# A change to a kernel

A Trainium2 kernel in Tile. Each change is traced through the code before it is run; then its result is given, and at the end why.

## The inputs

From the reference program:

~~~python
D_MODEL = 1024
BATCH = 1
SEQ = 256
DEPTH = 2
N_A_LAYERS = DEPTH // 2
N_B_LAYERS = DEPTH - N_A_LAYERS
N_DENSE = (DEPTH + 1) // 2
N_MOE = DEPTH // 2
CONV_K = 31
N_HEADS = 16
HEAD_DIM = D_MODEL // N_HEADS
MOBA_BLOCK = 256
MOBA_TOPK = 3
Q_CHUNK = 32
D_FF = ((8 * D_MODEL // 3 + 255) // 256) * 256
N_EXPERTS = 8
TOP_K_EXPERTS = 2
D_FF_EXPERT = 7 * D_MODEL // 2
ALPHA = (2.0 * DEPTH) ** 0.25
BETA = (8.0 * DEPTH) ** -0.25
LN_EPS = 1e-5
NEG_INF = -1e30
ADA_INIT = 0.5
kernel_name = "yoco_conformer_moba_deepnorm_moe"
_drawn_inputs = setup_inputs
def setup_inputs(seed: int = 0) -> dict:
    key = jax.random.key(seed)
    ks = jax.random.split(key, 32)
    D = D_MODEL
    def nrm(k, shape, std):
        return jax.random.normal(k, shape, dtype=jnp.float32) * std
    return {
        "x": nrm(ks[0], (BATCH, SEQ, D), 1.0),
        "c": nrm(ks[1], (BATCH, D), 1.0),
        "ada_w": nrm(ks[2], (DEPTH, D, 6 * D), ADA_INIT * D ** -0.5),
        "ada_b": nrm(ks[3], (DEPTH, 6 * D), 0.01),
        "ln_g": 1.0 + nrm(ks[4], (DEPTH, 2, D), 0.05),
        "ln_b": nrm(ks[5], (DEPTH, 2, D), 0.01),
        "conv_in_w": nrm(ks[6], (N_A_LAYERS, D, 2 * D), D ** -0.5),
        "conv_in_b": nrm(ks[7], (N_A_LAYERS, 2 * D), 0.01),
        "conv_dw_w": nrm(ks[8], (N_A_LAYERS, CONV_K, D), CONV_K ** -0.5),
        "conv_dw_b": nrm(ks[9], (N_A_LAYERS, D), 0.01),
        "conv_norm_g": 1.0 + nrm(ks[10], (N_A_LAYERS, D), 0.05),
        "conv_norm_b": nrm(ks[11], (N_A_LAYERS, D), 0.01),
        "conv_out_w": nrm(ks[12], (N_A_LAYERS, D, D), BETA * D ** -0.5),
        "conv_out_b": nrm(ks[13], (N_A_LAYERS, D), 0.01),
        "kv_ada_w": nrm(ks[14], (D, 2 * D), ADA_INIT * D ** -0.5),
        "kv_ada_b": nrm(ks[15], (2 * D,), 0.01),
        "w_kv": nrm(ks[16], (D, 2 * D), D ** -0.5),
        "w_q": nrm(ks[17], (N_B_LAYERS, D, D), D ** -0.5),
        "w_o": nrm(ks[18], (N_B_LAYERS, D, D), BETA * D ** -0.5),
        "ffn_w13": nrm(ks[19], (N_DENSE, D, 2 * D_FF), D ** -0.5),
        "ffn_w2": nrm(ks[20], (N_DENSE, D_FF, D), BETA * D_FF ** -0.5),
        "router_w": nrm(ks[21], (N_MOE, D, N_EXPERTS), D ** -0.5),
        "router_b": nrm(ks[22], (N_MOE, N_EXPERTS), 0.01),
        "moe_w13": nrm(ks[23], (N_MOE, N_EXPERTS, D, 2 * D_FF_EXPERT), D ** -0.5),
        "moe_w2": nrm(ks[24], (N_MOE, N_EXPERTS, D_FF_EXPERT, D), BETA * D_FF_EXPERT ** -0.5),
    }
def setup_inputs(seed=0):
    import zlib
    import numpy as np
    out = dict(_drawn_inputs(seed))
    spreads = {}
    factors = {'ada_b': 3.382,
     'conv_in_b': 5.185,
     'conv_dw_b': 4.795,
     'conv_norm_g': 2.732,
     'conv_norm_b': 20.804,
     'conv_out_b': 3.24,
     'kv_ada_b': 5.922,
     'router_b': 3.058}
    for name, (base, spread) in spreads.items():
        noise = np.random.default_rng([zlib.crc32(name.encode()), seed]).standard_normal(out[name].shape)
        drawn = base * np.exp(spread * noise) if base else spread * noise
        out[name] = jnp.asarray(drawn.astype(out[name].dtype))
    for name, factor in factors.items():
        out[name] = (out[name] * factor).astype(out[name].dtype)
    return out
~~~

## The kernel

This version passes the check below. Parts that the changes do not touch are left out, as marked.

~~~python
import math
from contextlib import ExitStack
import numpy as np
import concourse.bass as bass
import concourse.tile as tile
from concourse import mybir
from concourse.masks import make_identity
from concourse._compat import with_exitstack
F32 = mybir.dt.float32
F32R = mybir.dt.float32r
I32 = mybir.dt.int32
U32 = mybir.dt.uint32
AF = mybir.ActivationFunctionType
ALU = mybir.AluOpType
AX = mybir.AxisListType
P = 128
D = 1024
KB = D // P
S = 256
NT = S // P
CK = 31
H = 16
DH = 64
FF = 2816
NE = 8
FE = 3584
CAP = 128
ALPHA = (2.0 * 2) ** 0.25
EPS = 1e-5
SLOPES = [2.0 ** (-8.0 * (h + 1) / H) for h in range(H)]
MASKED = 2.56e32
_INS = ["x", "c", "ada_w", "ada_b", "ln_g", "ln_b", "conv_in_w", "conv_in_b", "conv_dw_w", "conv_dw_b",
        "conv_norm_g", "conv_norm_b", "conv_out_w", "conv_out_b", "kv_ada_w", "kv_ada_b", "w_kv", "w_q",
        "w_o", "ffn_w13", "ffn_w2", "router_w", "router_b", "moe_w13", "moe_w2"]
CONV_VECTOR = (((0, 0, CK), (2, 0, CK)), ((4, 0, CK), (5, 14, CK), (7, 24, CK)))
LN_ADD = ((1, 1),)
CONV_POOL = ((1, 0, CK), (3, 0, CK), (5, 0, 14))
CONV_TENSOR = ((6, 0, CK), (7, 0, 24))
@with_exitstack
def build(ctx: ExitStack, tc: tile.TileContext, a: dict, dbg: dict | None = None):
    nc = tc.nc
    cpool = ctx.enter_context(tc.tile_pool(name="cpool", bufs=1))
    wraw = ctx.enter_context(tc.tile_pool(name="wraw", bufs=6))
    wsp = ctx.enter_context(tc.tile_pool(name="wsp", bufs=3))
    act = ctx.enter_context(tc.tile_pool(name="act", bufs=1))
    tmp = ctx.enter_context(tc.tile_pool(name="tmp", bufs=2))
    small = ctx.enter_context(tc.tile_pool(name="small", bufs=2))
    psum = ctx.enter_context(tc.tile_pool(name="psum", bufs=4, space=bass.MemoryType.PSUM))
    def dump(name, ap):
        if dbg is not None and name in dbg:
            nc.sync.dma_start(dbg[name], ap)
    def after(*ins):
        stack = ExitStack()
        for i in ins:
            stack.enter_context(tc.issue_after(i.ins))
        return stack
    def mmps(name):
        return psum.tile([P, 512], F32, tag="mm", name=name, bufs=3)
    def accps(name):
        return psum.tile([P, 512], F32, tag="acc", name=name)
    def sideps(name):
        return psum.tile([P, 512], F32, tag="side", name=name, bufs=1)
    crows = small.tile([KB, P], F32, tag="crows", name="crows", bufs=1)
    nc.sync.dma_start(crows[:], a["c"][0].rearrange("(k p) -> k p", p=P))
    dwrows = tmp.tile([124, 2, P], F32, tag="g32", name="dwrows")
    nc.scalar.dma_start(dwrows[:], a["conv_dw_w"][0].rearrange("j (k p) -> (j k) p", p=P)
                        .rearrange("(u r) p -> r u p", u=2))
    ident = cpool.tile([P, P], F32, name="ident")
    make_identity(nc, ident)
    ones = cpool.tile([P, P], F32, name="ones")
    nc.gpsimd.memset(ones[:], 1.0)
    ps = mmps("ps_c")
    nc.tensor.transpose(ps[:, :KB], crows[:], ident[:KB, :KB])
    cact = cpool.tile([P, KB], F32, name="cact")
    nc.scalar.activation(cact[:], ps[:, :KB], AF.Sigmoid)
    nc.vector.tensor_tensor(cact[:], cact[:], ps[:, :KB], op=ALU.mult)
    crep = cpool.tile([P, KB, 32], F32, name="crep")
    nc.vector.tensor_copy(crep[:], cact[:, :, None].to_broadcast([P, KB, 32]))
    rows = tmp.tile([104, P], F32, tag="h32", name="rows")
    off = 0
    for nm, n in (("conv_in_b", 16), ("conv_dw_b", 8), ("conv_norm_g", 8), ("conv_norm_b", 8), ("ln_g", 32),
                  ("ln_b", 32)):
        ap = a[nm]
        dims = " ".join(f"d{i}" for i in range(len(ap.shape)))
        nc.scalar.dma_start(rows[off:off + n, :], ap.rearrange(f"{dims} -> ({dims})").rearrange("(k p) -> k p", p=P))
        off += n
    dwT = cpool.tile([P, CK * KB], F32, name="dwT")
    ps = mmps("ps_dw")
    for u in range(2):
        nc.tensor.transpose(ps[:, u * 124:(u + 1) * 124], dwrows[:, u, :], ident[:124, :124])
    nc.vector.tensor_copy(dwT[:], ps[:, :248])
    C_IN_B, C_DW_B, C_NG, C_NB, C_LNG, C_LNB = 0, 16, 24, 32, 40, 72
    xtm = act.tile([P, NT, D], F32, tag="xtm", name="xtm")
    def columns():
        cols = cpool.tile([P, 104], F32, name="cols")
        ps = mmps("ps_cols")
        nc.tensor.transpose(ps[:, :104], rows[:], ident[:104, :104])
        nc.vector.tensor_copy(cols[:], ps[:, :104])
        return cols
    spare = {"cout1": ("ab", 2), "cout2": ("ab", 2), "cout3": ("big0", 1), "e2_0_256": ("cd", 4), "eu0_1024_0": ("cd", 4), "eu0_1024_1": ("xtm", 1)}
    def load(src, shape, name, parts=1):
        if name in spare:
            tag, bufs = spare.pop(name)
            t = act.tile([P] + list(shape), F32, tag=tag, name=name, bufs=bufs)
        else:
            t = wraw.tile([P] + list(shape), F32, tag="raw", name=name)
        n = shape[0] // parts
        for i in range(parts):
            last_load[:] = [nc.sync.dma_start(t[:, i * n:(i + 1) * n], src[:, i * n:(i + 1) * n])]
        return t
    last_load = []
    last_split, last_mm, last_norm, last_gt = [], [], [], []
    def split(raw, shape, name, spare=False, parts=1, gates=(), sub=None):
        if spare:
            hi, lo = [act.tile([P] + list(shape), F32R, tag="cd", name=f"{name}_{u}", bufs=4) for u in "hl"]
        else:
            hi = wsp.tile([P] + list(shape), F32R, tag="whi", name=name + "_h")
            lo = wsp.tile([P] + list(shape), F32R, tag="wlo", name=name + "_l")
        n = shape[0] // parts
        for i in range(parts):
            ks = slice(i * n, (i + 1) * n)
            with after(*(gates[i] if gates else ())):
                ia = nc.scalar.activation(hi[:, ks], raw[:, ks], AF.Copy)
                iv = (sub or nc.vector).tensor_tensor(lo[:, ks], raw[:, ks], hi[:, ks].bitcast(F32), op=ALU.subtract)
        last_split[:] = [ia, iv]
        return hi, lo
    def wtile(src, shape, name, spare=False, parts=1, gates=()):
        return split(load(src, shape, name, 1 if gates else parts), shape, name, spare, parts, gates)
    def mm3(out, l, r, start, stop):
        (lh, ll), (rh, rl) = l, r
        nc.tensor.matmul(out, lh, rh, start=start, stop=False)
        nc.tensor.matmul(out, ll, rh, start=False, stop=False)
        return nc.tensor.matmul(out, lh, rl, start=False, stop=stop)
    class Ada:
        def __init__(self, w, b, name):
            self.w, self.b, self.name, self.k, self.raw, self.sum = w, b, name, [0, 0], {}, {}
            self.ps = sideps(name + "_ps")
        def fetch(self, h, n=KB // 2):
            for q in range(self.k[h], min(KB // 2, self.k[h] + n)):
                if (h, q) not in self.raw:
                    self.raw[h, q] = load(self.w[q * 2 * P:(q + 1) * 2 * P, h * D:(h + 1) * D]
                                          .rearrange("(j p) n -> p j n", p=P), [2, D], f"{self.name}_w{h}{q}",
                                              2 if (self.name, h, q) == ("e00", 0, 3) else 1)
        def step(self, h, n=KB // 2):
            self.fetch(h, n)
            for q in range(self.k[h], min(KB // 2, self.k[h] + n)):
                raw = self.raw.pop((h, q))
                for j in range(2):
                    for g in range(4):
                        nc.tensor.matmul(self.ps[32 * g:32 * g + 32, h * 256:(h + 1) * 256], crep[:, 2 * q + j, :],
                                         raw[:, j, g * 256:(g + 1) * 256], start=(q == 0 and j == 0),
                                         stop=(q == KB // 2 - 1 and j == 1))
            self.k[h] = min(KB // 2, self.k[h] + n)
        def vstep(self, h, n=KB // 2):
            self.fetch(h, n)
            for q in range(self.k[h], min(KB // 2, self.k[h] + n)):
                raw = self.raw.pop((h, q))
                for j in range(2):
                    w, c = raw[:, j, :], cact[:, 2 * q + j:2 * q + j + 1]
                    if h not in self.sum:
                        self.sum[h] = tmp.tile([P, D], F32, tag="gm", name=f"{self.name}_s{h}"), q
                        nc.vector.tensor_scalar(self.sum[h][0][:], w, c, None, op0=ALU.mult)
                    else:
                        s = self.sum[h][0]
                        nc.vector.scalar_tensor_tensor(s[:], w, c, s[:], op0=ALU.mult, op1=ALU.add)
            self.k[h] = min(KB // 2, self.k[h] + n)
        def done(self, h):
            self.step(h)
            if h in self.sum:
                s, q = self.sum.pop(h)
                for g in range(4):
                    nc.tensor.matmul(self.ps[32 * g:32 * g + 32, h * 256:(h + 1) * 256], ones[:, :32],
                                     s[:, g * 256:(g + 1) * 256], start=(q == 0), stop=True)
            bias = tmp.tile([P, 256], F32, tag="adab", name=f"{self.name}_b{h}", bufs=2)
            nc.sync.dma_start(bias[:], self.b[h * D:(h + 1) * D].rearrange("(g n) -> g n", g=4)[:, None, :]
                              .to_broadcast([4, 32, 256]))
            e = small.tile([P, 256], F32, tag="adae", name=f"{self.name}_e{h}", bufs=2)
            nc.vector.tensor_tensor(e[:], self.ps[:, h * 256:(h + 1) * 256], bias[:], op=ALU.add)
            return e
    def ada_cols(e, name):
        c = small.tile([P, KB], F32, tag="adac", name=name + "_c", bufs=9)
        ps = mmps(name + "_tr")
        for m in range(2):
            nc.tensor.transpose(ps[:, m * P:(m + 1) * P], e[:, m * P:(m + 1) * P], ident[:])
        nc.vector.tensor_copy(c[:].rearrange("p (g m) -> p g m", g=4),
                              ps[:, :2 * P].rearrange("p (m g r) -> p g m r", m=2, g=4)[:, :, :, 0])
        return c
    def row_parts(e, name, bank=mmps):
        for g in range(4):
            ps = bank(f"{name}_ps{g}")
            gs = slice(32 * g, 32 * g + 1)
            nc.tensor.matmul(ps[:, :256], ones[gs, :], e[gs, :], start=True, stop=True)
            yield slice(g * 256, (g + 1) * 256), ps[:, :256]
    def gate_row(e, name, bank=mmps):
        r = act.tile([P, D], F32, tag="grow", name=name, bufs=1)
        for sl, ps in row_parts(e, name, bank):
            nc.scalar.activation(r[:, sl], ps, AF.Copy, bias=1.0)
        return r
    def row_bcast(src, name, tag="row", bufs=2):
        r = act.tile([P, D], F32, tag=tag, name=name, bufs=bufs)
        nc.sync.dma_start(r[:], src[None, :].to_broadcast([P, D]))
        return r
    def affine(sc, sh, ln, name):
        A = small.tile([P, KB], F32, tag="affA", name=name + "_A", bufs=4)
        B = small.tile([P, KB], F32, tag="affB", name=name + "_B", bufs=4)
        if ln is None:
            nc.vector.tensor_scalar(A[:], sc, 1.0, None, op0=ALU.add)
            nc.vector.tensor_copy(B[:], sh)
        else:
            g = cols[:, C_LNG + 8 * ln:C_LNG + 8 * ln + 8]
            b = cols[:, C_LNB + 8 * ln:C_LNB + 8 * ln + 8]
# ... lines 212 to 215 left out
    def pair8(name, tag, shape=(KB, S)):
        n = {"ab": 2, "cd": 4}[tag]
        return [act.tile([P] + list(shape), F32R, tag=tag, name=f"{name}_{u}", bufs=n) for u in "hl"]
    def to_dmajor(src, name):
        pss = [accps(f"{name}_tr{q}") for q in range(KB // 2)]
        for t in range(NT):
            for q in range(KB // 2):
                for j in range(2):
                    k = 2 * q + j
                    tr = nc.tensor.transpose(pss[q][:, j * S + t * P:j * S + (t + 1) * P],
                                             src[:, t, k * P:(k + 1) * P], ident[:])
        last_mm[:] = [tr]
        return pss
    def modulate(pss, aff, name, tag):
        (A, B), (hh, hl) = aff, pair8(name, tag)
        for q, ps in enumerate(pss):
            h32 = tmp.tile([P, 2, S], F32, tag="h32", name=f"{name}_f{q}")
            ks = slice(2 * q, 2 * q + 2)
            for j in range(2):
                k = 2 * q + j
                la = nc.scalar.activation(h32[:, j, :], ps[:, j * S:(j + 1) * S], AF.Identity,
                                          scale=A[:, k:k + 1], bias=B[:, k:k + 1])
            nc.vector.tensor_copy(hh[:, ks, :], h32[:])
            lv = nc.vector.tensor_tensor(hl[:, ks, :], h32[:], hh[:, ks, :].bitcast(F32), op=ALU.subtract)
        return (hh, hl), (la, lv)
    def rstd_of(var, name, n=1, out=None):
        w = small.tile([P, 3, n], F32, tag=f"lnw{n}", name=name + "_w")
        v, t, r = w[:, 0], w[:, 1], w[:, 2]
        nc.vector.tensor_scalar(v, var, EPS, None, op0=ALU.add)
        nc.vector.tensor_scalar(t.bitcast(I32), v.bitcast(I32), 1, None, op0=ALU.arith_shift_right)
        nc.vector.tensor_scalar(r.bitcast(I32), t.bitcast(I32), -1, 0x5F3759DF, op0=ALU.mult, op1=ALU.add)
        nc.vector.tensor_scalar(v, v, -0.5, None, op0=ALU.mult)
        for i in range(3):
            if n == 1:
                nc.vector.scalar_tensor_tensor(t, r, v, r, op0=ALU.mult, op1=ALU.mult)
            else:
                nc.vector.tensor_tensor(t, r, r, op=ALU.mult)
                nc.vector.tensor_tensor(t, t, v, op=ALU.mult)
            to = r if out is None or i < 2 else out
            nc.vector.scalar_tensor_tensor(to, t, 1.5, r, op0=ALU.add, op1=ALU.mult)
        return to
    def post_ln(acc, G, XB, name):
        xhat = act.tile([P, NT, D], F32, tag="big0", name=name)
        for t in range(NT):
            st = small.tile([P, 2, 6], F32, tag="bnst", name=f"{name}_st{t}")
            for n in range(2):
                sl = slice(n * 512, (n + 1) * 512)
                nc.vector.tensor_tensor(xhat[:, t, sl], acc[t][n][:], G[:, sl], op=ALU.mult)
                (nc.vector if (t, n) in LN_ADD else nc.gpsimd).tensor_tensor(xhat[:, t, sl], xhat[:, t, sl],
                                                                            XB[:, t, sl], op=ALU.add)
                nc.vector.bn_stats(st[:, n, :], xhat[:, t, sl])
            mv = small.tile([P, 2], F32, tag="bnmv", name=f"{name}_mv{t}")
            nc.vector.bn_aggr(mv[:], st[:])
            r = rstd_of(mv[:, 1:2], f"{name}_{t}")
            h = D if t == NT - 1 else 0
            nmr = small.tile([P, 1], F32, tag="bnnm", name=f"{name}_nm{t}")
            if h < D:
                nc.vector.scalar_tensor_tensor(nmr[:], mv[:, 0:1], -1.0, r, op0=ALU.mult, op1=ALU.mult)
                nc.scalar.activation(xhat[:, t, h:], xhat[:, t, h:], AF.Identity, scale=r, bias=nmr[:])
            if h > 0:
                last_norm[:] = [nc.vector.tensor_scalar(xhat[:, t, :h], xhat[:, t, :h], mv[:, 0:1], r,
                                                        op0=ALU.subtract, op1=ALU.mult)]
        return xhat
    def ln_rows(ln):
        l, i = divmod(ln, 2)
        return row_bcast(a["ln_g"][l, i], f"lng{ln}"), row_bcast(a["ln_b"][l, i], f"lnb{ln}")
    def next_xb(xhat, rows, name):
        xb = act.tile([P, NT, D], F32, tag="xtm", name=name)
# ... lines 284 to 294 left out
    def rows_tm(acc, tiles, nrows):
        for t in range(NT):
            ts = slice(t * P, (t + 1) * P)
            for n in range(2):
                cs = slice(n * 512, (n + 1) * 512)
                for r0, (gh, gl, b0), (wh, wl) in tiles:
                    for j in range(2):
                        last_mm[:] = [mm3(acc[t][n][:], (gh[:, b0 + j, ts], gl[:, b0 + j, ts]), (wh[:, j, cs], wl[:, j, cs]),
                            r0 + j * P == 0, r0 + j * P == nrows - P)]
    def row_tile(w, r0, name, spare=False):
        return wtile(w[r0:r0 + 2 * P, :].rearrange("(k p) n -> p k n", p=P), [2, D], f"{name}{r0}", spare)
    def proj_tm(hT, w, name, behind=()):
        acc = [[accps(f"{name}_a{t}{n}") for n in range(2)] for t in range(NT)]
        tiles = [(q * 2 * P, (hT[0], hT[1], 2 * q), w[q] if isinstance(w, list) else row_tile(w, q * 2 * P, name))
                 for q in range(KB // 2)]
        for i, part in enumerate((tiles[:1], tiles[1:2], tiles[2:])):
            with after(*behind[i:i + 1]):
                rows_tm(acc, part, D)
        return acc
    def coltile(w, c0, width, q, name, parts=1, gates=()):
        if f"{name}_{q}" in early:
            return early.pop(f"{name}_{q}")
        n = 2048 // width
        return wtile(w[q * n * P:(q + 1) * n * P, c0:c0 + width].rearrange("(k p) n -> p k n", p=P), [n, width],
                     f"{name}_{q}", parts=parts, gates=gates)
    early = {}
    def colchunk(w, c0, width, name, lead=(), parts=1):
        return list(lead) + [coltile(w, c0, width, q, name, parts) for q in range(len(lead), KB * width // 2048)]
    def dmajor(ps, tiles, hT):
        k0 = 0
        for wh, wl in tiles:
            n = wh.shape[1]
            for f in range(2 * len(ps)):
                out = ps[f // 2][:, f % 2 * S:(f % 2 + 1) * S]
                fs = slice(f * P, (f + 1) * P)
                for k in range(n):
                    mm3(out, (wh[:, k, fs], wl[:, k, fs]), (hT[0][:, k0 + k, :], hT[1][:, k0 + k, :]),
                        k0 + k == 0 and f % 2 == 0, k0 + k == KB - 1 and f % 2 == 1)
            k0 += n
    aw, ab = a["ada_w"], a["ada_b"]
    def ada_group(l, g, name):
        return Ada(aw[l, :, g * 2048:(g + 1) * 2048], ab[l, g * 2048:(g + 1) * 2048], name)
    dgs = {}
    def tap_w(i, j):
        return dwT[:, j * KB + i:j * KB + i + 1]
    def conv_diag(i, u):
        dgs[i, u] = act.tile([P, 16, P], F32, tag="cd", name=f"dg{i}_{u}", bufs=4)
        for j in range(16 * u, min(dict((b, e) for b, _, e in CONV_TENSOR)[i], 16 * u + 16)):
            nc.scalar.activation(dgs[i, u][:, j % 16, :], ident[:], AF.Copy, scale=tap_w(i, j))
    for i, u in ((CONV_TENSOR[0][0], 0), (CONV_TENSOR[0][0], 1), (CONV_TENSOR[1][0], 0)):
        conv_diag(i, u)
    e00 = ada_group(0, 0, "e00")
    e00.step(1)
    e00.step(0, 1)
    nc.sync.dma_start(xtm[:], a["x"][0].rearrange("(t p) d -> p t d", p=P))
    cols = columns()
    xps = to_dmajor(xtm, "x")
    c00c = ada_cols(e00.done(1), "c00c")
    c00h = ada_cols(e00.done(0), "c00h")
    A, B = affine(c00c[:], c00h[:], None, "aff0")
    hT, behind = modulate(xps, (A, B), "h0", "ab")
    U = act.tile([P, KB, S + CK - 1], F32, tag="big0", name="U")
    nc.gpsimd.memset(U[:, :, 0:CK - 1], 0.0)
    dw = act.tile([P, KB, S], F32, tag="cd", name="dw", bufs=4)
    win = a["conv_in_w"][0]
    def conv_vector(grp):
        dst, ps = {}, [accps(f"cvv{i}") for i, _, _ in grp]
        for u, (i, j0, j1) in enumerate(grp):
            dst[i] = dw[:, i, :] if j0 == 0 else tmp.tile([P, S], F32, tag="g32", name=f"cp{i}")[:]
        for j in range(CK):
            for u, (i, j0, j1) in enumerate(grp):
                part = ps[u][:, :S]
                if j == j0:
                    nc.vector.tensor_scalar(part, U[:, i, j:j + S], tap_w(i, j),
                                            cols[:, C_DW_B + i:C_DW_B + i + 1] if j == 0 else None, op0=ALU.mult,
                                            **({"op1": ALU.add} if j == 0 else {}))
                elif j0 < j < j1:
                    nc.vector.scalar_tensor_tensor(part if j < j1 - 1 else dst[i], U[:, i, j:j + S], tap_w(i, j), part,
                                                   op0=ALU.mult, op1=ALU.add)
        return dst
    conv_last, conv_evac = [], []
    def conv_pool(i, j0, j1):
        nc.scalar.activation(dw[:, i, :], U[:, i, j0:j0 + S], AF.Identity, scale=tap_w(i, j0),
                             bias=cols[:, C_DW_B + i:C_DW_B + i + 1])
        for b0 in range(j0 + 1, j1, 4):
            pr = tmp.tile([P, 4, S], F32, tag="gm", name=f"pr{i}_{b0}")
            for j in range(b0, min(j1, b0 + 4)):
                ia = nc.scalar.activation(pr[:, j - b0, :], U[:, i, j:j + S], AF.Copy, scale=tap_w(i, j))
                iv = nc.gpsimd.tensor_tensor(dw[:, i, :], dw[:, i, :], pr[:, j - b0, :], op=ALU.add)
                conv_last[:] = [ia, iv]
    def conv_tensor(i, j0, j1):
        ps = mmps(f"cv{i}")
        for j in range(j0, j1):
            nc.tensor.matmul(ps[:, :S], dgs[i, j // 16][:, j % 16, :], U[:, i, j:j + S], start=(j == j0),
                             stop=(j == j1 - 1))
        conv_evac[:] = [nc.scalar.activation(dw[:, i, :], ps[:, :S], AF.Identity, bias=cols[:, C_DW_B + i:C_DW_B + i + 1])]
    for ch in range(4):
        with after(*(() if ch == 0 else behind)):
            wg = colchunk(win, D + ch * 256, 256, f"cig{ch}", parts=1 if ch else 2)
        ps = mmps(f"cgp{ch}")
        sg = tmp.tile([P, 2, S], F32, tag="h32", name=f"sg{ch}")
        dmajor([ps], wg, hT)
        for j in range(2):
            i = ch * 2 + j
            nc.scalar.activation(sg[:, j, :], ps[:, j * S:(j + 1) * S], AF.Sigmoid,
                                 bias=cols[:, C_IN_B + 8 + i:C_IN_B + 9 + i])
        with after(*behind):
            wa = colchunk(win, ch * 256, 256, f"cia{ch}")
        ps = mmps(f"cap{ch}")
# ... lines 404 to 414 left out
    with after(*last_load):
        bout = row_bcast(a["conv_out_b"][0], "bout")
        lnr = ln_rows(0)
    e01 = ada_group(0, 1, "e01")
# ... lines 419 to 424 left out
    for i, j0, j1 in (p for grp in CONV_VECTOR for p in grp):
        if j0:
            conv_last.append(nc.vector.tensor_tensor(dw[:, i, :], dw[:, i, :], parts[i], op=ALU.add))
    dump("U", U[:, :, CK - 1:])
    dump("dw", dw[:])
    wout = []
    for q in range(KB // 2):
        raw = load(a["conv_out_w"][0][q * 2 * P:(q + 1) * 2 * P, :].rearrange("(k p) n -> p k n", p=P), [2, D], f"cout{q}")
        with after(*conv_last, *(conv_evac if q else ())):
            wout.append(split(raw, [2, D], f"cout{q}", q == 3, sub=nc.gpsimd))
    bst = small.tile([P, NT, KB // 2, 6], F32, tag="cnst", name="cn_st", bufs=1)
    for i, k0 in enumerate((0, 2, 4, 6)):
        ps = mmps(f"cn_tr{k0}")
# ... lines 438 to 442 left out
    mv = small.tile([P, NT, 2], F32, tag="cnmv", name="cn_mv", bufs=1)
    for t in range(NT):
        nc.vector.bn_aggr(mv[:, t, :], bst[:, t])
    rn = small.tile([P, 2, NT], F32, tag="cnrn", name="cn_rn", bufs=1)
    rc = rstd_of(mv[:, :, 1], "cn", n=NT)
    dgm = tmp.tile([P, 2 * NT, P], F32, tag="g32", name="cn_dg")
# ... lines 449 to 469 left out
    for q in range(KB // 2):
# ... lines 471 to 474 left out
        z32 = tmp.tile([P, 2, S], F32, tag="h32", name=f"z{q}")
# ... lines 476 to 502 left out
    def ffn_up(c0, width, lead=()):
        nb = width // P
        gt = act.tile([P, 2, nb, S], F32R, tag="cd", name=f"gt{c0}", bufs=4)
# ... lines 506 to 510 left out
        for q, ps in enumerate(pss):
            ss.append(tmp.tile([P, 512], F32, tag="h32", name=f"s{c0}_{q}"))
# ... lines 513 to 516 left out
        for q, ps in enumerate(pss):
            g = tmp.tile([P, 512], F32, tag="g32", name=f"g{c0}_{q}")
# ... lines 519 to 524 left out
    def ffn_down(parts):
        rows_tm(acc, [(r0, b0, row_tile(w2, r0, "f2_")) for r0, b0 in parts], FF)
# ... lines 527 to 569 left out
    with after(*last):
        lead.append(coltile(wq, 0, 512, 1, "qk0q"))
    hkv, last = modulate(pss, akv, "hkv", "ab")
    qT = act.tile([P, KB, S], F32, tag="big0", name="qT")
    kT = act.tile([P, KB, S], F32, tag="cd", name="kT", bufs=4)
    V = act.tile([P, NT, D], F32, tag="cd", name="V", bufs=4)
    for ch in range(2):
        for w, hh, dst, sc in ((wq, hq, qT, DH ** -0.5), (wkv, hkv, kT, 1.0)):
            with after(*last):
                wt = colchunk(w, ch * 512, 512, f"qk{ch}{'q' if dst is qT else 'k'}", lead)
            lead = ()
            pss = [mmps(f"qkps{ch}{q}") for q in range(2)]
            dmajor(pss, wt, hh)
            for q, ps in enumerate(pss):
                b0 = ch * 4 + 2 * q
                nc.scalar.activation(dst[:, b0:b0 + 2, :].rearrange("p k s -> p (k s)"), ps[:], AF.Copy, scale=sc)
        if ch == 0:
            with after(last_split[1]):
# ... lines 588 to 591 left out
    SP = [(0, P), (P, P + S)]
    dist = act.tile([P, P + S], F32, tag="dist", name="dist")
    for t in range(NT):
        ds = dist[:, SP[t][0]:SP[t][1]]
        w = SP[t][1] - SP[t][0]
        nc.gpsimd.iota(ds, pattern=[[-1, w]], base=t * P, channel_multiplier=1, allow_small_or_imprecise_dtypes=True)
        nc.gpsimd.affine_select(out=ds, in_=ds, pattern=[[-1, w]], compare_op=ALU.is_ge, fill=MASKED,
                                base=t * P, channel_multiplier=1)
    def scores(hb, bank):
        sc = act.tile([P, 2, P + S], F32, tag="cd", name=f"sc{hb}", bufs=4)
        mx = small.tile([P, NT, 2], F32, tag="mx", name=f"mx{hb}")
        sm = small.tile([P, NT, 2], F32, tag="sm", name=f"sm{hb}")
        for u in range(2):
            us = slice(u * DH, (u + 1) * DH)
            pss = bank(f"pss{hb}_{u}")
            for t, (c0, c1) in enumerate(SP):
                nc.tensor.matmul(pss[:, c0:c1], qT[us, hb, t * P:(t + 1) * P], kT[us, hb, :c1 - c0],
                                 start=True, stop=True)
            nc.vector.scalar_tensor_tensor(sc[:, u, :], dist[:], -SLOPES[2 * hb + u], pss[:, :P + S],
                                           op0=ALU.mult, op1=ALU.add)
        for t, (c0, c1) in enumerate(SP):
            nc.vector.tensor_reduce(mx[:, t, :], sc[:, :, c0:c1], axis=AX.X, op=ALU.max, negate=True)
            for u in range(2):
                nc.scalar.activation(sc[:, u, c0:c1], sc[:, u, c0:c1], AF.Exp, bias=mx[:, t, u:u + 1],
                                     accum_out=sm[:, t, u:u + 1])
        nc.vector.reciprocal(sm[:], sm[:])
        for t, (c0, c1) in enumerate(SP):
            for u in range(2):
                nc.vector.tensor_scalar(sc[:, u, c0:c1], sc[:, u, c0:c1], sm[:, t, u:u + 1], None, op0=ALU.mult)
# ... lines 621 to 626 left out
    for t in range(NT):
        for n in range(2):
            nc.scalar.activation(V[:, t, n * 512:(n + 1) * 512], acc[t][n][:], AF.Copy)
    oh, ol = pair8("o", "ab")
    pvs = []
    for hb in range(KB):
        sc = scs.pop(hb)
        pso = mmps(f"pso{hb}")
        PT = tmp.tile([P, 2, S + P], F32, tag="gm", name=f"PT{hb}")
        psT = [mmps(f"psT{hb}_{u}") for u in range(2)]
        for u in range(2):
            for t, (c0, c1) in enumerate(SP):
                for kt in range(t + 1):
                    d0 = t * P if kt == 0 else S
                    nc.tensor.transpose(psT[u][:, d0:d0 + P], sc[:, u, c0 + kt * P:c0 + (kt + 1) * P], ident[:])
            nc.scalar.activation(PT[:, u, :], psT[u][:, :S + P], AF.Copy)
        for u in range(2):
            us = slice(u * DH, (u + 1) * DH)
            vs = slice((2 * hb + u) * DH, (2 * hb + u + 1) * DH)
            nc.tensor.matmul(pso[us, 0:S], V[:, 0, vs], PT[:, u, 0:S], start=True, stop=False)
            pvs.append(nc.tensor.matmul(pso[us, P:S], V[:, 1, vs], PT[:, u, S:S + P], start=False, stop=True))
        nc.scalar.activation(oh[:, hb, :], pso[:, :S], AF.Copy)
        nc.vector.tensor_tensor(ol[:, hb, :], pso[:, :S], oh[:, hb, :].bitcast(F32), op=ALU.subtract)
        if hb + 2 < KB:
# ... lines 651 to 653 left out
    sel = cpool.tile([P, NE], F32, name="sel")
# ... lines 655 to 657 left out
    rw = act.tile([P, KB, 32], F32, tag="dist", name="rw")
    nc.gpsimd.memset(rw[:], 0.0)
    nc.sync.dma_start(rw[:, :, :NE], a["router_w"][0].rearrange("(k p) e -> p k e", p=P))
    rb = act.tile([P, NE], F32, tag="rb", name="rb")
    nc.sync.dma_start(rb[:], a["router_b"][0][None, :].to_broadcast([P, NE]))
    ioe = small.tile([P, CAP], F32, tag="ioe", name="ioe", bufs=1)
    nc.gpsimd.iota(ioe[:], pattern=[[1, CAP]], base=0, channel_multiplier=0, allow_small_or_imprecise_dtypes=True)
    tri = cpool.tile([P, P], F32, name="tri")
    nc.gpsimd.affine_select(out=tri[:], in_=ones[:], pattern=[[1, P]], compare_op=ALU.is_gt, fill=0.0, base=0,
                            channel_multiplier=-1)
    xh2 = post_ln(acc, G11, xb, "xh2")
# ... lines 669 to 672 left out
    A, B = affine(c12c[:], c11h[:], 2, "aff3")
    psl = mmps("logits")
    for q, ps in enumerate(pss):
        h32 = tmp.tile([P, 2, S], F32, tag="h32", name=f"r_f{q}")
        for j in range(2):
            k = 2 * q + j
            if j == 0:
                la = nc.scalar.activation(h32[:, j, :], ps[:, j * S:(j + 1) * S], AF.Identity, scale=A[:, k:k + 1],
                                          bias=B[:, k:k + 1])
            else:
                lv = nc.vector.tensor_scalar(h32[:, j, :], ps[:, j * S:(j + 1) * S], A[:, k:k + 1], B[:, k:k + 1],
                                             op0=ALU.mult, op1=ALU.add)
            g = k % 4
            nc.tensor.matmul(psl[32 * g:32 * g + 32, :S], rw[:, k, :], h32[:, j, :], start=(k < 4), stop=(k >= 4))
    lead.append(coltile(a["moe_w13"][0, 0], 0, 512, 1, "eu0_0", 2, [last_norm, [lv]]))
    lgT = tmp.tile([P, S], F32, tag="g32", name="lgT")
    nc.scalar.activation(lgT[:], psl[:, :S], AF.Copy)
    psl = mmps("logits_t")
    for t in range(NT):
        nc.tensor.matmul(psl[:, t * NE:(t + 1) * NE], lgT[:, t * P:(t + 1) * P], sel[:], start=True, stop=True)
    xgh, xgl = pair8("xg", "ab", (NT, D))
    for t in range(NT):
        with after(*([la] if t else [])):
            nc.scalar.activation(xgh[:, t, :], xh2[:, t, :], AF.Copy)
            nc.gpsimd.tensor_tensor(xgl[:, t, :], xh2[:, t, :], xgh[:, t, :].bitcast(F32), op=ALU.subtract)
    lg = small.tile([P, NT, NE], F32, tag="lg", name="lg", bufs=1)
    nc.vector.tensor_tensor(lg[:], psl[:, :NT * NE].rearrange("p (t e) -> p t e", t=NT),
                            rb[:, None, :].to_broadcast([P, NT, NE]), op=ALU.add)
    dump("lg", lg[:])
    top = small.tile([P, NT, 8], F32, tag="top", name="top", bufs=1)
    tix = small.tile([P, NT, 8], U32, tag="tix", name="tix", bufs=1)
# ... lines 704 to 706 left out
    tif = small.tile([P, NT, 2], F32, tag="tif", name="tif", bufs=1)
    nc.vector.tensor_copy(tif[:], tix[:, :, 0:2])
    pick = small.tile([P, NT, 2, NE], F32, tag="pick", name="pick", bufs=1)
    nc.vector.tensor_tensor(pick[:], ioe[:, None, None, :NE].to_broadcast([P, NT, 2, NE]),
                            tif[:, :, :, None].to_broadcast([P, NT, 2, NE]), op=ALU.is_equal)
    M = small.tile([P, NT, NE], F32, tag="M", name="M", bufs=1)
# ... lines 713 to 717 left out
    m1 = small.tile([P, NT, NE], F32, tag="m1", name="m1", bufs=1)
    nc.vector.tensor_scalar(m1[:], M[:], -4096.0, 4096.0, op0=ALU.mult, op1=ALU.add)
    pos = small.tile([P, NT, NE], F32, tag="pos", name="pos", bufs=1)
    last_pos = nc.vector.tensor_tensor(pos[:], m1[:], psp[:, 0:2 * NE].rearrange("p (t e) -> p t e", t=NT), op=ALU.add)
    pos2 = small.tile([P, NT, NE], F32, tag="pos2", name="pos2", bufs=1)
    gates = small.tile([P, NT, NE], F32, tag="gates", name="gates", bufs=1)
    cmi = small.tile([P, 1], I32, tag="cmi", name="cmi", bufs=1)
    w01 = small.tile([P, 2, NT], F32, tag="w01", name="w01", bufs=1)
    nc.vector.tensor_tensor(w01[:, 1, :], top[:, :, 1], top[:, :, 0], op=ALU.subtract)
    nc.scalar.activation(w01[:, 1, :], w01[:, 1, :], AF.Exp)
    def route_rest():
        nc.vector.tensor_scalar(w01[:, 0, :], w01[:, 1, :], 1.0, None, op0=ALU.add)
        nc.vector.reciprocal(w01[:, 0, :], w01[:, 0, :])
        nc.vector.tensor_tensor(w01[:, 1, :], w01[:, 1, :], w01[:, 0, :], op=ALU.mult)
        for t in range(NT):
            nc.vector.tensor_scalar(gates[:, t, :], pick[:, t, 0, :], w01[:, 0, t:t + 1], None, op0=ALU.mult)
            nc.vector.scalar_tensor_tensor(gates[:, t, :], pick[:, t, 1, :], w01[:, 1, t:t + 1], gates[:, t, :],
                                           op0=ALU.mult, op1=ALU.add)
        nc.vector.tensor_scalar(pos2[:], pos[:], -float(CAP), None, op0=ALU.add)
        psn = mmps("cnt")
        nc.tensor.matmul(psn[:, 0:NE], ones[:], M[:, 0, :], start=True, stop=False)
        nc.tensor.matmul(psn[:, 0:NE], ones[:], M[:, 1, :], start=False, stop=True)
        cmax = small.tile([P, 1], F32, tag="cmax", name="cmax", bufs=1)
        nc.vector.tensor_reduce(cmax[:], psn[:, 0:NE], axis=AX.X, op=ALU.max)
        nc.vector.tensor_copy(cmi[:], cmax[:])
    e12_1 = e12.done(1)
    class Gather:
        def __init__(self, e0, n, posx, name):
            self.n, self.name = n, name
            self.oneh = tmp.tile([P, NT, n, CAP], F32R, tag="oneh", name=name + "_P", bufs=1)
            for t in range(NT):
                for i in range(n):
                    self.last = nc.vector.tensor_scalar(self.oneh[:, t, i, :], ioe[:], posx[:, t, e0 + i:e0 + i + 1],
                                                        None, op0=ALU.is_equal)
            self.xe = [act.tile([P, 2, KB, CAP], F32R, tag="cd", name=f"{name}_x{i}", bufs=4) for i in range(n)]
            self.pt = [act.tile([P, S], F32R, tag="pt", name=f"{name}_pt{i}", bufs=4) for i in range(n)]
        def block(self, k, bank=mmps):
            n, w = self.n, self.n * CAP
            ps = bank(f"{self.name}_ps{k}")
            for t in range(NT):
                for u, src in enumerate((xgh, xgl)):
                    nc.tensor.matmul(ps[:, :w], src[:, t, k * P:(k + 1) * P],
                                     self.oneh[:, t].rearrange("p n c -> p (n c)"),
                                     start=(t == 0 and u == 0), stop=(t == NT - 1 and u == 1))
            x32 = tmp.tile([P, n, CAP], F32, tag="h32", name=f"{self.name}_f{k}")
            nc.scalar.activation(x32[:].rearrange("p n c -> p (n c)"), ps[:, :w], AF.Identity, scale=A[:, k:k + 1],
                                 bias=B[:, k:k + 1])
            for i in range(n):
                hi = self.xe[i][:, 0, k, :]
                nc.vector.tensor_copy(hi, x32[:, i, :])
                self.last = nc.vector.tensor_tensor(self.xe[i][:, 1, k, :], x32[:, i, :], hi.bitcast(F32),
                                                    op=ALU.subtract)
        def transposes(self):
            for i in range(self.n):
                ps = sideps(f"{self.name}_pt{i}")
                for t in range(NT):
                    nc.tensor.transpose(ps[:, t * P:(t + 1) * P], self.oneh[:, t, i, :].bitcast(F32), ident[:])
                nc.scalar.activation(self.pt[i][:], ps[:, :S], AF.Copy)
        def result(self):
            return [(x[:, 0], x[:, 1], p) for x, p in zip(self.xe, self.pt)]
    def exp_up(e, j, xe, lead=()):
        w = a["moe_w13"][0, e]
        ps = []
        for c0 in (j * 512, FE + j * 512):
            wt = colchunk(w, c0, 512, f"eu{e}_{c0}", lead)
            lead = ()
            ps.append(mmps(f"eup{e}_{c0}"))
            for k in range(KB):
                wh, wl = wt[k // 4]
# ... lines 787 to 789 left out
        s = tmp.tile([P, 512], F32, tag="h32", name=f"es{e}_{j}")
        g = tmp.tile([P, 512], F32, tag="g32", name=f"eg{e}_{j}")
# ... lines 792 to 796 left out
        gt = tmp.tile([P, 2, 4, CAP], F32R, tag="gm", name=f"egt{e}_{j}")
        gh, gl = gt[:, 0], gt[:, 1]
        ghf = gh.rearrange("p m c -> p (m c)")
        ia = nc.scalar.activation(ghf, pt[:], AF.Copy)
        iv = nc.vector.tensor_tensor(gl.rearrange("p m c -> p (m c)"), pt[:], ghf.bitcast(F32), op=ALU.subtract)
        last_gt[:] = [ia, iv] + last_gt[:2]
        return e, j, gh, gl
    oacc = {}
    def exp_down(e, j, gh, gl):
# ... lines 806 to 809 left out
        if e == NE - 1 and j == FE // 512 - 1:
            for n in range(2):
                src = w[j * 512:(j + 1) * 512, n * 512:(n + 1) * 512].rearrange("(k p) n -> p k n", p=P)
                parts = [(0, 4)] if n == 0 else [(0, 2), (2, 4)]
                name = f"e2_{e}_last{n}"
                raw = wraw.tile([P, 4, 512], F32, tag="raw", name=name)
                hi = wsp.tile([P, 4, 512], F32R, tag="whi", name=name + "_h")
                lo = wsp.tile([P, 4, 512], F32R, tag="wlo", name=name + "_l")
                for k0, k1 in parts:
                    nc.sync.dma_start(raw[:, k0:k1], src[:, k0:k1])
                for k0, k1 in parts:
                    with after(*last_gt[1 - n:2]):
                        nc.scalar.activation(hi[:, k0:k1], raw[:, k0:k1], AF.Copy)
                        nc.vector.tensor_tensor(lo[:, k0:k1], raw[:, k0:k1], hi[:, k0:k1].bitcast(F32),
                                                op=ALU.subtract)
                for u, (x, y) in enumerate(((gh, hi), (gl, hi), (gh, lo))):
                    for m in range(4):
                        nc.tensor.matmul(o[n][:], x[:, m, :], y[:, m, :], start=False, stop=u == 2 and m == 3)
# ... lines 828 to 837 left out
    def weigh(e):
        o = oacc.pop(e)
        om = act.tile([P, 2, 2, 512], F32R, tag="big0", name=f"om{e}")
        for n in range(2):
            ns = slice(n * 512, (n + 1) * 512)
            og = tmp.tile([P, 512], F32, tag="g32", name=f"og{e}_{n}")
            nc.vector.tensor_tensor(og[:], o[n][:], G12[:, ns], op=ALU.mult)
            nc.scalar.activation(om[:, n, 0, :], og[:], AF.Copy)
            nc.vector.tensor_tensor(om[:, n, 1, :], og[:], om[:, n, 0, :].bitcast(F32), op=ALU.subtract)
        return om
    def combine(e, om, pt, n):
        ns = slice(n * 512, (n + 1) * 512)
        for t in range(NT):
            ps = mmps(f"cb{e}_{n}{t}")
            nc.tensor.matmul(ps[:], pt[:, t * P:(t + 1) * P], om[:, n, 0, :], start=True, stop=False)
            nc.tensor.matmul(ps[:], pt[:, t * P:(t + 1) * P], om[:, n, 1, :], start=False, stop=True)
            onto(e, ps, t, ns)
    def onto(e, ps, t, ns):
        nc.vector.scalar_tensor_tensor(xb[:, t, ns], ps[:], gates[:, t, e:e + 1], xb[:, t, ns], op0=ALU.mult,
                                       op1=ALU.add)
    def finish(e, pt):
        o = oacc.pop(e)
        for n in range(2):
            ns = slice(n * 512, (n + 1) * 512)
            og = tmp.tile([P, 512], F32, tag="g32", name=f"og{e}_{n}")
            nc.vector.tensor_tensor(og[:], o[n][:], G12[:, ns], op=ALU.mult)
            for t in range(NT):
                ps = mmps(f"cb{e}_{n}{t}")
                nc.tensor.matmul(ps[:], pt[:, t * P:(t + 1) * P].bitcast(F32), og[:], start=True, stop=True)
                onto(e, ps, t, ns)
    def experts(posx, name, lead=None, first=None, fin=None):
        gat = Gather(0, 2, posx, f"{name}0")
        hot = gat.last
# ... lines 871 to 874 left out
        for e in range(NE):
            for j in range(FE // 512):
                if first is not None and (e, j) in first:
                    with after(*(last_gt[2:] if j > 1 else ())):
                        first[e, j]()
                if e == j == 0 and first is not None:
                    with after(hot):
                        early["eu0_3584_0"] = coltile(a["moe_w13"][0, 0], FE, 512, 0, "eu0_3584")
                    with after(gat.last):
                        nxt = exp_up(e, j, xes[e], lead)
                    with after(gat.last, *last_mm):
                        gat.transposes()
                else:
                    nxt = exp_up(e, j, xes[e])
                    if e == j == 0:
                        gat.transposes()
                if e > 0 and j in (2, 3) and first is not None:
                    combine(e - 1, om, xes[e - 1][2], j - 2)
                if pend is not None:
                    exp_down(*pend)
                if e > 0 and j == 0:
                    if first is not None:
                        om = weigh(e - 1)
                    else:
                        finish(e - 1, xes[e - 1][2])
                pend = nxt
                if e % 2 and e < NE - 1:
                    if j == 1:
                        with after(*last_gt[2:]):
                            gat = Gather(e + 1, 2, posx, f"{name}{e + 1}")
                    elif 2 <= j < 6:
                        gat.block(2 * j - 4)
                        gat.block(2 * j - 3)
                    elif j == 6:
                        gat.transposes()
                        xes += gat.result()
                if e == NE - 1 and j == 0 and fin is not None:
                    fin()
        exp_down(*pend)
        finish(NE - 1, xes[NE - 1][2])
    fin = []
    def fin_rows():
        fin.append(row_bcast(a["ln_g"][1, 1], "fin_g"))
        fin.append(row_bcast(a["ln_b"][1, 1], "fin_b"))
    G12 = None
    def gate2():
        nonlocal G12
        G12 = gate_row(e12_1, "G12")
    def resid():
        nonlocal xb
        xb = next_xb(xh2, lnr, "xb3")
    experts(pos, "g", lead, {(0, 1): route_rest, (0, 4): gate2, (0, 5): resid}, fin_rows)
    g, b = fin
    mvf = small.tile([P, NT, 2], F32, tag="mvf", name="mvf", bufs=1)
    rf = small.tile([P, NT], F32, tag="rf", name="rf", bufs=1)
    xo = act.tile([P, NT, D], F32, tag="big0", name="xo")
    def final_norm(name):
        for t in range(NT):
            st = small.tile([P, 2, 6], F32, tag="bnst", name=f"{name}_st{t}")
            for n in range(2):
                nc.vector.bn_stats(st[:, n, :], xb[:, t, n * 512:(n + 1) * 512])
            nc.vector.bn_aggr(mvf[:, t, :], st[:])
        rstd_of(mvf[:, :, 1], name, NT, rf[:])
        for t in range(NT):
            for n in range(2):
                ns = slice(n * 512, (n + 1) * 512)
                nc.vector.scalar_tensor_tensor(xo[:, t, ns], xb[:, t, ns], mvf[:, t, 0:1], g[:, ns], op0=ALU.subtract,
                                               op1=ALU.mult)
# ... lines 943 to 947 left out
    for t in range(NT):
        for n in range(2):
            ns = slice(n * 512, (n + 1) * 512)
            nc.vector.scalar_tensor_tensor(xo[:, t, ns], xo[:, t, ns], rf[:, t:t + 1], b[:, ns], op0=ALU.mult,
                                           op1=ALU.add)
            nc.sync.dma_start(a["out"][0, t * P:(t + 1) * P, ns], xo[:, t, ns])
def kernel(**inputs):
    import numpy as _np
# ... lines 956 to 961 left out
    for name in _INS:
        v = _np.ascontiguousarray(inputs[name])
        arrays[f"in_{name}_dram"] = v
        args[name] = nc.dram_tensor(f"in_{name}_dram", v.shape, _mybir.dt.from_np(v.dtype), kind="ExternalInput").ap()
    args["out"] = nc.dram_tensor("out_0_dram", (1, S, D), F32, kind="ExternalOutput").ap()
# ... lines 967 to 971 left out
~~~

## The check

Each version is built for the chip and then run in the instruction-level simulator with its race detector on. The run must end, and the outputs must be finite and agree with the reference within bounds. A version can fail by a data race, a semaphore race, a deadlock, NaN or inf, wrong values, a read of memory that it has not written, or a refusal by the build. The simulator fills memory that was never written with NaN and refuses most reads of bytes that still belong to an earlier tile. Tile gives a tile its slot at its first write; tiles of one tag take their slots in the order in which the code first writes them, while other ready work may be reordered; a deadlock over slots is found when the kernel is built. The race detector takes semaphore waits and drains, with what follows from them, as order. Queue order serves between TensorE's matmuls and transposes, except in the row-tile case below; on another engine it does not order a compute instruction's write after an earlier compute instruction's read, whatever the distance. It also counts as data races, when nothing orders them, two engines on one PSUM bank and 32-partition quadrant, reads included; two matmuls from different row tiles of one tiling mode into one bank and quadrant; and two Pool instructions in which different Q7 cores both read or both write the same 16 partitions, the cores being counted from each operand's start partition. A wait on an engine's compute instruction covers its earlier compute instructions. Most reads of SBUF or PSUM bytes last written under another tensor's name are refused, padding included.

## Change 1, to the kernel above

~~~diff
--- before.py
+++ after.py
@@ -40,8 +40,8 @@
 def build(ctx: ExitStack, tc: tile.TileContext, a: dict, dbg: dict | None = None):
     nc = tc.nc
     cpool = ctx.enter_context(tc.tile_pool(name="cpool", bufs=1))
-    wraw = ctx.enter_context(tc.tile_pool(name="wraw", bufs=6))
-    wsp = ctx.enter_context(tc.tile_pool(name="wsp", bufs=3))
+    wraw = ctx.enter_context(tc.tile_pool(name="wraw", bufs=8))
+    wsp = ctx.enter_context(tc.tile_pool(name="wsp", bufs=2))
     act = ctx.enter_context(tc.tile_pool(name="act", bufs=1))
     tmp = ctx.enter_context(tc.tile_pool(name="tmp", bufs=2))
     small = ctx.enter_context(tc.tile_pool(name="small", bufs=2))
~~~

### Trace

1. There is a single hunk, with two lines. `wraw` goes from `bufs=6` to `bufs=8`, which affects tag `raw` (weight tiles as DMA-loaded). `wsp` goes from `bufs=3` to `bufs=2`, which affects tags `whi` and `wlo` (the split halves read by the matmuls). No shape, index, PSUM bank or engine changes.

2. Space. Weight tiles have 2048 fp32 per partition: `[2, D]`, `[4, 512]`, or `[8, 256]`. That is 8192 bytes each. Before: 6 × 8192 + 2 × 3 × 8192 = 98304 bytes. After: 8 × 8192 + 2 × 2 × 8192 = 98304 bytes. The total is identical, so no space refusal follows.

3. More raw slots. Could a ring of eight deadlock or expose stale bytes? Each `load` writes the whole tile with `nc.sync.dma_start(t[:, i * n:(i + 1) * n], ...)` before `split` or `step` reads it. A larger ring only delays reuse. This closes.

4. Fewer split slots, ordinary use. In `colchunk(..., 512, ...)` there are tiles q=0 and q=1, each with one `whi` and one `wlo`. `dmajor` runs tiles in the outer loop, so tile 0 is released before tile 1 is finished, and a following tile gets that slot. In `proj_tm` without a list, four row tiles are named, but `rows_tm` consumes tiles `[:1]`, `[1:2]`, `[2:]` in order. Tile 2 waits for tile 0's matmuls, whose activation pair does not depend on tile 2's split. Two slots suffice there.

5. Expert start. `lead` holds `eu0_0` tiles, then `early["eu0_3584_0"]` makes a further one before `exp_up` consumes `lead`. Does that third tile block? `after(hot)` and `after(gat.last)` name DVE instructions, so they add edges only on DVE. The `lead` matmuls need `xes[0]`, made from `xgh`, `xgl` and `oneh`, none of which uses `wsp`. The printed lines show no cycle; part of `experts` is left out.

6. Convolution output weights. The loop
`wout.append(split(raw, [2, D], f"cout{q}", q == 3, sub=nc.gpsimd))`
makes four splits before any matmul uses them. Only q=3 has `spare` true and goes to tag `cd`. So q=0, 1, 2 take three `whi` and three `wlo` slots, exactly the old count. With two slots: cout0 takes slot 0, cout1 slot 1, and cout2's first write waits until every reader of cout0_h has finished.

7. Who reads cout0_h? Besides the subtraction in `split`, the matmuls of `proj_tm` on the list `wout`, part `tiles[:1]`. These multiply it with the normalised convolution activations, so they wait for that pair. Can the scheduler do the norm work while cout2 waits? Other ready work may be reordered, so waiting alone is no failure. The question is whether the norm depends on cout2.

8. Where cout2's raw data lives: `spare = {"cout1": ("ab", 2), "cout2": ("ab", 2), "cout3": ("big0", 1), ...}`. Both `ab` slots are held by raw cout1 and raw cout2 after `h0` is released. Raw cout2 is released only after its split has read it, which step 6 puts behind cout0's matmuls.

9. Which slots does the activation pair take? The lines near `z32` that allocate it are left out. `pair8` admits only `{"ab": 2, "cd": 4}`. On `cd`, `dw` holds one slot and the split cout3_h and cout3_l hold two, leaving one. A pair needs two, and `dw` appears to remain the source during the q loop over `z32`. That leaves `ab` as the fitting home, though the allocation is not printed.

10. With `ab`, the cycle closes. The pair's second tile needs raw cout2's slot; raw cout2 needs its split; the split needs cout0's `whi` slot; cout0 is released by matmuls that need the pair. With three slots, cout2's split ran without any matmul, which also explains why only q=3 was sent to `cd`. No reordering breaks the cycle, since tiles of one tag are first written in code order.

11. Remaining places. `exp_down`'s last tiles `e2_{e}_last0` and `_last1` take one `whi` and one `wlo` each and follow tiles consumed by earlier matmuls, so two slots suffice. Values are untouched by slot counts, and Tile generates the waits on slot reuse, so races are not suggested.

12. Weighing. Space is equal and the raw ring is harmless. The fault met first is the slot cycle cout2 split → cout0 release → projection matmul → `ab` pair → raw cout2 release. It rests on the pair's unprinted tag, which the `cd` count makes very likely to be `ab`. The forecast is a deadlock over slots, found at build time.

Verdict before the run: it deadlocks (chance of passing: 12 in 100).

### Result

The version deadlocked.

~~~text
DeadlockException: Deadlock detected!
Tile rw_4747 (needed by I-4748, InstMemset from kernel.py::659) is waiting for a slot of tag 'dist' of pool 'act' (bufs=1); all of that tag's slots are held by dist_4123.
Tile lnb0_1071 (needed by I-1072, InstDMACopy from kernel.py::201) is waiting for a slot of tag 'row' of pool 'act' (bufs=2); all of that tag's slots are held by bout_1067, lng0_1069.
Tile cout2_h_1222 (needed by I-1224, InstActivation from kernel.py::123) is waiting for a slot of tag 'whi' of pool 'wsp' (bufs=2); all of that tag's slots are held by cout0_h_1210, cout1_h_1216.
Tile ekv_b0_2462 (needed by I-2463, InstDMACopy from kernel.py::175) is waiting for a slot of tag 'adab' of pool 'tmp' (bufs=2); all of that tag's slots are held by e02_b0_1518, e02_b1_1559.
Tile fa0_1_1692 (needed by I-1693, InstDMACopy from kernel.py::109) is waiting for a slot of tag 'raw' of pool 'wraw' (bufs=8); all of that tag's slots are held by e02_w10_1371, e02_w11_1373, e02_w12_1375, e02_w13_1377, ekv_w00_1564, ekv_w01_1566, ekv_w02_1568, fa0_0_1512.
Tile z_l_1380 (needed by I-1387, InstTensorTensor from kernel.py::481) is waiting for a slot of tag 'ab' of pool 'act' (bufs=2); all of that tag's slots are held by cout2_1220, z_h_1379.
Tile z2_1397 (needed by I-1398, InstActivation from kernel.py::478) is waiting for a slot of tag 'h32' of pool 'tmp' (bufs=2); all of that tag's slots are held by z0_1383, z1_1390.
If the tiles on a line above must be live at the same time, raise bufs= for their tag or give some of them another tag.
  line 967, in kernel: with _tile.TileContext(nc, schedule_with_timeline_sim=True) as tc:
~~~

## Trying a fix

Steps 6 to 10 found this fault. The message confirms the pair: cout2_h_1222 waits for whi held by cout0_h_1210 and cout1_h_1216, and z_l_1380 waits for ab held by cout2_1220 and z_h_1379. The repair takes raw cout2 out of ab, leaving it in the enlarged raw ring.

~~~diff
--- before.py
+++ after.py
@@ -98,5 +98,5 @@
         nc.vector.tensor_copy(cols[:], ps[:, :104])
         return cols
-    spare = {"cout1": ("ab", 2), "cout2": ("ab", 2), "cout3": ("big0", 1), "e2_0_256": ("cd", 4), "eu0_1024_0": ("cd", 4), "eu0_1024_1": ("xtm", 1)}
+    spare = {"cout1": ("ab", 2), "cout3": ("big0", 1), "e2_0_256": ("cd", 4), "eu0_1024_0": ("cd", 4), "eu0_1024_1": ("xtm", 1)}
     def load(src, shape, name, parts=1):
         if name in spare:
~~~

Raw cout1 leaves ab after its split, so z_h and z_l both get slots, the first projection part can run, and cout0_h frees whi for cout2. Raw cout2 occupies one of eight raw slots meanwhile, leaving seven against the former six. Pool sizes do not change. The remaining risk is another place, likely in left-out lead or FFN lines, that needs a third split slot and was hidden by this deadlock. Chance of passing: 81 in 100.

The patched version passed the check.

The run confirms that the ring opens once raw cout2 is out of `ab`, and that two `wsp` slots then suffice in this kernel; the risk the forecast placed in left-out lines did not show. It does not prove the patched version on a chip, where it was not run. The patch cures the fault for the check and keeps both lines of the change. It gives up one `raw` slot while cout2 waits for its split.

## Why change 1 failed

The deciding rule comes from the message and the code: a slot is reused only once its holder is released, and here each holder waits on another. Before the change the third slot of `wsp` protected the `wout` loop, because cout2 could then be split, and its raw tile released, before any projection matmul ran.

On a chip. The build stops while the instructions are being ordered, so no program exists and nothing reaches a chip.

The trace in hindsight. Steps 6 to 10 decided the case and hold. Step 9 inferred the `ab` home of the activation pair from `pair8` and a `cd` count, since the allocating lines are left out; the message confirms it. The message also agrees with "second tile" in step 10. The two-slot claims of steps 4, 5 and 11, which the failing build left open, are borne out by the patched version as far as the check goes: it builds and passes with `bufs=2` on `wsp`. The space sum of step 2 recounts to 98304 bytes both ways, and the patch leaves it unchanged.

To carry over. When a change lowers `bufs` of a tag, count the tiles of that tag that the code writes before the first of them is released, and check whether that release depends on a tile still waiting, or on a slot whose holder, such as the raw source of that tile, is released only after it. An equal byte total shows nothing about this.
